# A change to a kernel

A Trainium2 kernel in Tile. Each change is traced through the code before it is run; then its result is given, and at the end why.

## The inputs

From the reference program:

~~~python
D_MODEL = 2048
BATCH = 1
SEQ = 256
DEPTH = 2
D_MIX = D_MODEL
EPS = 1e-6
SWA_HEAD_DIM = 64
SWA_HEADS = D_MIX // 2 // SWA_HEAD_DIM
SWA_KV_HEADS = 4
SWA_GROUP = SWA_HEADS // SWA_KV_HEADS
SWA_WIDTH = SWA_HEADS * SWA_HEAD_DIM
SWA_KV_WIDTH = SWA_KV_HEADS * SWA_HEAD_DIM
WINDOW = 128
ROT_DIM = SWA_HEAD_DIM // 4
ROPE_THETA = 500000.0
SG_WIDTH = D_MIX // 4
SG_GROUPS = 8
SG_GROUP_DIM = SG_WIDTH // SG_GROUPS
SG_CHUNK = 128
GLA_HEADS = 4
GLA_WIDTH = D_MIX // 4
GLA_DV = GLA_WIDTH // GLA_HEADS
GLA_DK = GLA_DV // 2
GLA_KEY_WIDTH = GLA_HEADS * GLA_DK
GLA_GATE_RANK = 16
GLA_GATE_TAU = 16.0
GLA_CHUNK = 64
IN_SIZES = (SWA_WIDTH, SWA_KV_WIDTH, SWA_KV_WIDTH,
            SG_WIDTH, SG_WIDTH,
            GLA_KEY_WIDTH, GLA_KEY_WIDTH, GLA_WIDTH,
            GLA_GATE_RANK,
            D_MIX)
IN_PROJ_WIDTH = SWA_WIDTH + 2 * SWA_KV_WIDTH + 2 * SG_WIDTH + 2 * GLA_KEY_WIDTH + GLA_WIDTH + GLA_GATE_RANK + D_MIX
CHUNK = 64
Q_BLOCK = 128
HA = 8
HB = 4
def setup_inputs(seed=0):
    out = dict(first_inputs(seed))
    for name, value in second_inputs(seed + 1).items():
        if name != "x":
            out[name + "_2"] = value
    return out
def setup_inputs(seed=0):
    import zlib
    import numpy as np
    out = dict(_drawn_inputs(seed))
    spreads = {}
    factors = {'swa_sinks': 7.861,
     'sg_ln_g': 6.328,
     'sg_ln_b': 8.0,
     'gla_b_gate': 3.141,
     'gla_norm_g': 2.973,
     'attn_norm_2': 3.655,
     'q_a_norm_2': 8.0,
     'kv_a_norm_2': 8.0,
     'lambda_q1_2': 7.929,
     'lambda_q2_2': 3.064,
     'lambda_k2_2': 3.648,
     'diff_subln_2': 5.616,
     'rel_bias_2': 7.268,
     'final_norm_2': 2.797}
    for name, (base, spread) in spreads.items():
        noise = np.random.default_rng([zlib.crc32(name.encode()), seed]).standard_normal(out[name].shape)
        drawn = base * np.exp(spread * noise) if base else spread * noise
        out[name] = __import__('jax').numpy.asarray(drawn.astype(out[name].dtype))
    for name, factor in factors.items():
        out[name] = (out[name] * factor).astype(out[name].dtype)
    return out
~~~

## The kernel

This version passes the check below. Parts that the changes do not touch are left out, as marked.

~~~python
import itertools
import math
from contextlib import ExitStack
import numpy as np
import concourse.bass as bass
import concourse.tile as tile
from concourse import mybir
from concourse._compat import with_exitstack
F32 = mybir.dt.float32
F32R = mybir.dt.float32r
I32 = mybir.dt.int32
U32 = mybir.dt.uint32
AF = mybir.ActivationFunctionType
ALU = mybir.AluOpType
AX = mybir.AxisListType
PSUM = bass.MemoryType.PSUM
ADD, SUB, MUL, MAX, MIN = ALU.add, ALU.subtract, ALU.mult, ALU.max, ALU.min
P = 128
S = 256
D = 2048
KT = D // P
DEPTH = 2
N1 = DEPTH
N2 = DEPTH
EPS = 1e-6
NEG = -1e30
DFF = 4 * D
C_ID, C_REV, C_ONE = 0, 128, 256
C_INV = 384
C_MISC = C_INV + 8
C_SWA = C_MISC + 8
C_CS = C_SWA + 256
C_LEV = C_CS + 128
C_CUM = C_LEV + 6 * 128
C_TAIL = C_CUM + 128
C_GM = C_TAIL + 128
C_MASK = C_GM + 7 * 128
C_MREV = C_MASK + 256
C_ALIBI = C_MREV + 256
C_END = C_ALIBI + 1024
# ... lines 41 to 87 left out
):
    nc = tc.nc
    V, A, PE, G = nc.vector, nc.scalar, nc.tensor, nc.gpsimd
    const = ctx.enter_context(tc.tile_pool(name="const", bufs=1))
    wp = ctx.enter_context(tc.tile_pool(name="wp", bufs=3))
    ring = ctx.enter_context(tc.tile_pool(name="ring", bufs=1))
    half = ctx.enter_context(tc.tile_pool(name="half", bufs=5))
    gacc = ctx.enter_context(tc.tile_pool(name="gacc", bufs=1))
    dr = ctx.enter_context(tc.tile_pool(name="dr", bufs=1, space=bass.MemoryType.DRAM))
    sm = ctx.enter_context(tc.tile_pool(name="sm", bufs=36))
    mm = ctx.enter_context(tc.tile_pool(name="mm", bufs=3, space=PSUM))
    aux = ctx.enter_context(tc.tile_pool(name="aux", bufs=4, space=PSUM))
    fin = ctx.enter_context(tc.tile_pool(name="fin", bufs=1, space=PSUM))
    uid = itertools.count()
    BUFS = {"act": 42, "pr": 6, "s": 4, "pT": 3, "y": 4, "k": 6}
    def tm(tag, shape=(P, 512), dt=F32):
        return ring.tile(list(shape), dt, tag=tag, bufs=BUFS[tag], name=f"{tag}{next(uid)}")
    def act_tile():
        return tm("act", (P, 2, S), F32R)
    def small(n=16):
        return sm.tile([P, 16], F32, tag="s", name=f"s{next(uid)}")[:, :n]
    def half_tile():
        return half.tile([P, S], F32, tag="h", name=f"h{next(uid)}")
    def gate_load(t, on):
        V.tensor_copy(out=t[0:1, 0:1], in_=on)
    def bank(pool=None, shape=(P, 512)):
        pool = pool or aux
        return pool.tile(list(shape), F32, tag="b", name=f"b{next(uid)}")
    C_RES = C_SWA
    cs = const.tile([P, C_RES], F32, name="cs")
# ... lines 118 to 122 left out
    junk = const.tile([P, 512], mybir.dt.bfloat16, name="junk")
    X = [[None] * 4 for _ in range(2)]
    def x_load(src, on=None):
        for n in range(4):
            for t in range(2):
                X[t][n] = tm("act")
                if on is not None:
                    gate_load(X[t][n], on)
                nc.sync.dma_start(out=X[t][n], in_=src[t * P:(t + 1) * P, n * 512:(n + 1) * 512])
    fm = const.tile([P, 3 * P], F32, name="fm")
    fmap = {}
    def fm_load(g, parts):
        st = tm("y")
        n = 0
        for names, ap in parts:
            r = ap.shape[0]
            (nc.sync if g == 0 else nc.gpsimd).dma_start(out=st[n:n + r, :P], in_=ap)
            for i, name in enumerate(names):
                fmap[name] = g * P + n + i * (r // len(names))
            n += r
        pb = bank()
        PE.transpose(pb[:, :n], st[:n, :P], ident[:n, :n])
        V.tensor_copy(out=fm[:, g * P:g * P + n], in_=pb[:, :n])
    def both(name, ap):
        return [(name, l) for l in range(DEPTH)], ap.rearrange("l (r p) -> (l r) p", p=P)
    fm_load(0, [(["c"], c.rearrange("l (r p) -> (l r) p", p=P))])
    def fill_fm():
        fm_load(1, [both("bmod", b_mod), both("gpre", g_pre)])
        fm_load(2, [both("gpost", g_post), both("an", attn_norm_2), both("mn", mlp_norm_2), both("qn", q_a_norm_2),
                    both("kvn", kv_a_norm_2)])
    def fv(name, k0=0, n=1):
        o = fmap[name] + k0
        return fm[:, o:o + n]
    sc = const.tile([P, KT], F32, name="sc")
    A.activation(out=sc, in_=fv("c", 0, KT), func=AF.Silu)
    sink_bc = const.tile([P, DEPTH, 16], F32, name="sink_bc")
    def gain_row(ap):
        o = const.tile([P, P], F32, tag="gain", name=f"gain{next(uid)}")
        nc.sync.dma_start(out=o, in_=ap.partition_broadcast(P))
        return o
    sgb = const.tile([P, DEPTH, 8], F32, name="sgb")
    def fill_vectors():
        nc.gpsimd.dma_start(out=sink_bc, in_=swa_sinks.partition_broadcast(P))
        for l in range(DEPTH):
            st = tm("y")
            nc.gpsimd.dma_start(out=st[:8, :P], in_=sg_b[l])
            pb = bank()
            PE.transpose(pb[:, :8], st[:8, :P], ident[:8, :8])
            V.tensor_copy(out=sgb[:, l, :], in_=pb[:, :8])
    lam_init = [0.8 - 0.6 * math.exp(-0.3 * l) for l in range(DEPTH)]
    neglam = const.tile([P, DEPTH], F32, name="neglam")
    def fill_lambda():
        lt = tm("y", (P, 4, DEPTH, 64))
        for i, v in enumerate((lambda_q1_2, lambda_k1_2, lambda_q2_2, lambda_k2_2)):
            nc.gpsimd.dma_start(out=lt[:, i], in_=v.partition_broadcast(P))
        lp = tm("y", (P, 2, DEPTH, 64))
        for i in range(2):
            V.tensor_tensor(out=lp[:, i], in0=lt[:, 2 * i], in1=lt[:, 2 * i + 1], op=MUL)
        ls = small(4)
        V.tensor_reduce(out=ls.rearrange("p (i l) -> p i l", i=2), in_=lp, axis=AX.X, op=ADD)
        le = small(4)
        A.activation(out=le, in_=ls, func=AF.Exp)
        V.tensor_tensor(out=neglam, in0=le[:, 2:4], in1=le[:, 0:2], op=SUB)
        for l in range(DEPTH):
            V.tensor_scalar(out=neglam[:, l:l + 1], in0=neglam[:, l:l + 1], scalar1=-lam_init[l],
                            scalar2=None, op0=ADD)
    def copy(eng, out, in_):
        if eng is A:
            A.copy(out=out, in_=in_)
        else:
            V.tensor_copy(out=out, in_=in_)
    def rstd(ss, n, width):
        a = small(width)
        V.tensor_scalar(out=a, in0=ss, scalar1=1.0 / n, scalar2=EPS, op0=MUL, op1=ADD)
        r = small(width)
        G.tensor_tensor(out=r, in0=a, in1=neghalf.to_broadcast([P, width]), op=ALU.pow)
        return r
    def put(dst, ps, scale=None):
        hi, lo = dst[:, 0, :], dst[:, 1, :]
        if scale is None:
            A.copy(out=hi, in_=ps)
            V.tensor_tensor(out=lo, in0=ps, in1=hi.bitcast(F32), op=SUB)
        else:
            A.activation(out=hi, in_=ps, func=AF.Copy, scale=scale)
            V.scalar_tensor_tensor(out=lo, in0=ps, scalar=scale, in1=hi.bitcast(F32), op0=MUL, op1=SUB)
    def put_sb(dst, full):
        hi, lo = dst[:, 0, :], dst[:, 1, :]
        A.copy(out=hi, in_=full)
        V.tensor_tensor(out=lo, in0=full, in1=hi.bitcast(F32), op=SUB)
    def raw_tile(tag="raw"):
        return wp.tile([P, 1024], F32, tag=tag, bufs={"raw": 5, "rawm": 2}[tag], name=f"{tag}{next(uid)}")
    def split(src, n):
        hi = wp.tile([P, 1024], F32R, tag="hi", name=f"hi{next(uid)}")
        lo = wp.tile([P, 1024], F32R, tag="lo", name=f"lo{next(uid)}")
        A.copy(out=hi[:, :n], in_=src)
        V.tensor_tensor(out=lo[:, :n], in0=src, in1=hi[:, :n].bitcast(F32), op=SUB)
        return hi, lo
    def w_unit(w, k0, n0, n):
        for k in range(k0, k0 + 4, 2):
            raw = raw_tile()
            nc.sync.dma_start(
                out=raw[:, :2 * n].rearrange("p (k n) -> p k n", k=2),
                in_=w[k * P:(k + 2) * P, n0:n0 + n].rearrange("(k p) n -> p k n", p=P))
            hi, lo = split(raw[:, :2 * n], 2 * n)
            yield (k, [(hi[:, j * n:(j + 1) * n], lo[:, j * n:(j + 1) * n]) for j in range(2)])
    def three(ps, xa, xb, wh, wl, first, last):
        PE.matmul(ps, lhsT=xa, rhs=wh, start=first, stop=False)
        PE.matmul(ps, lhsT=xa, rhs=wl, start=False, stop=False)
        PE.matmul(ps, lhsT=xb, rhs=wh, start=False, stop=last)
    bg = {"work": iter(()), "rate": 0.0, "due": 0.0}
    def background(gens, rate):
        bg.update(work=itertools.chain(*gens), rate=rate, due=0.0)
    def pump():
        bg["due"] += bg["rate"]
        while bg["due"] >= 1.0:
            bg["due"] -= 1.0
            next(bg["work"], None)
    def drain():
        for _ in bg["work"]:
            pass
    def gemm_chunk(w, xT, units, n0, n, after_unit=None):
        ps = [bank(mm) for _ in range(2)]
        for k0 in units:
            for kk, pairs in w_unit(w, k0, n0, n):
                for j, (wh, wl) in enumerate(pairs):
                    for t in range(2):
                        a = xT[kk + j]
                        three(ps[t][:, :n], a[:, 0, t * P:(t + 1) * P], a[:, 1, t * P:(t + 1) * P],
                              wh, wl, kk + j == units[0], kk + j == units[-1] + 3)
            if after_unit:
                after_unit()
        return [p[:, :n] for p in ps]
    def gemm(w, xT, units, chunks, evict, after_unit=None):
        for ci, (n0, n) in enumerate(chunks):
            ps = gemm_chunk(w, xT, units, n0, n, after_unit)
            for t in range(2):
                evict(ci, t, ps[t])
# ... lines 260 to 276 left out
    def turn(srcs, eng, m=None, tag="k"):
        pb = bank()
        for j, a in enumerate(srcs):
            if m is None:
                PE.transpose(pb[:, j * P:(j + 1) * P], a, ident)
            else:
                PE.matmul(pb[:, j * P:(j + 1) * P], lhsT=a, rhs=m, start=True, stop=True)
        o = tm(tag)
        copy(eng, o[:, :len(srcs) * P], pb[:, :len(srcs) * P])
        return o
    def y_turn(dst, ytm):
        for jj in range(0, 4, 2):
            pb = bank(shape=(P, 2, S))
            for j in range(2):
                for t in range(2):
                    PE.transpose(pb[:, j, t * P:(t + 1) * P], ytm[t][:, (jj + j) * P:(jj + j + 1) * P], ident)
            for j in range(2):
                put(dst[jj + j], pb[:, j, :])
    ssx = {}
    def x_done(t, n):
        if n == 0:
            ssx[t] = small(4)
        j = junk
        A.activation(out=j, in_=X[t][n], func=AF.Square, accum_out=ssx[t][:, n:n + 1])
    def x_rstd(t):
        a = small(1)
        V.tensor_reduce(out=a, in_=ssx[t], axis=AX.X, op=ADD)
        return rstd(a, D, 1)
    rope = const.tile([P, 2, 2, 16], F32, name="rope")
    def pieces(v):
        o, rest = [], v
        for _ in range(2):
            e = math.floor(math.log2(rest))
            q = math.floor(rest / 2.0 ** (e - 11)) * 2.0 ** (e - 11)
            o.append(q)
            rest -= q
        return o + [float(np.float32(rest))]
    magic = 1.5 * 2.0 ** 23
    def nearest(src, period):
        k = small(16)
        V.tensor_scalar(out=k, in0=src, scalar1=1.0 / period, scalar2=magic, op0=MUL, op1=ADD)
        V.tensor_scalar(out=k, in0=k, scalar1=-magic, scalar2=None, op0=ADD)
        return k
    def take(src, k, piece):
        V.scalar_tensor_tensor(out=src, in0=k, scalar=-piece, in1=src, op0=MUL, op1=ADD)
    def fill_rope():
        pi_ = tm("y", (2, P), I32)
        nc.gpsimd.dma_start(out=pi_, in_=positions.rearrange("o (t p) -> (o t) p", p=P))
        pf = tm("y", (2, P), F32)
        V.tensor_copy(out=pf, in_=pi_)
        pb = bank()
        PE.transpose(pb[:, :2], pf, ident[:2, :2])
        ps2 = small(2)
        V.tensor_copy(out=ps2, in_=pb[:, :2])
        ang = small(16)
        for t in range(2):
            V.tensor_scalar(out=ang[:, 8 * t:8 * t + 8], in0=cs[:, C_INV:C_INV + 8], scalar1=ps2[:, t:t + 1],
                            scalar2=None, op0=MUL)
        big, two = pieces(2048 * math.pi), pieces(2 * math.pi)
        k1 = nearest(ang, 2048 * math.pi)
        take(ang, k1, big[0])
        take(ang, k1, big[1])
        k2 = nearest(ang, 2 * math.pi)
        take(ang, k2, two[0])
        take(ang, k2, two[1])
        take(ang, k1, big[2])
        take(ang, k2, two[2])
        k3 = nearest(ang, 2 * math.pi)
        for q in two:
            take(ang, k3, q)
        lim = 3.1415925
        V.tensor_scalar(out=ang, in0=ang, scalar1=lim, scalar2=-lim, op0=MIN, op1=MAX)
        sn = small(16)
        A.activation(out=sn, in_=ang, func=AF.Sin)
        ab = small(16)
        V.scalar_tensor_tensor(out=ab, in0=ang, scalar=-1.0, in1=ang, op0=MUL, op1=MAX)
        V.tensor_scalar(out=ab, in0=ab, scalar1=-1.0, scalar2=math.pi / 2, op0=MUL, op1=ADD)
        cn = small(16)
        A.activation(out=cn, in_=ab, func=AF.Sin)
        for t in range(2):
            for j in range(2):
                V.tensor_copy(out=rope[:, t, 0, 8 * j:8 * j + 8], in_=cn[:, 8 * t:8 * t + 8])
            V.tensor_scalar(out=rope[:, t, 1, 0:8], in0=sn[:, 8 * t:8 * t + 8], scalar1=-1.0, scalar2=None, op0=MUL)
            V.tensor_copy(out=rope[:, t, 1, 8:16], in_=sn[:, 8 * t:8 * t + 8])
    def rotate(buf, nh, cos2, sin2, hf):
        m1 = half_tile() if nh * 2 * hf <= S else tm("s")
        m2 = half_tile() if nh * 2 * hf <= S else tm("y")
        a = m1[:, :nh * 2 * hf].rearrange("p (h d) -> p h d", h=nh)
        b = m2[:, :nh * 2 * hf].rearrange("p (h d) -> p h d", h=nh)
        V.tensor_tensor(out=a, in0=buf, in1=cos2.unsqueeze(1).to_broadcast([P, nh, 2 * hf]), op=MUL)
        V.tensor_tensor(out=b[:, :, :hf], in0=buf[:, :, hf:],
                        in1=sin2[:, :hf].unsqueeze(1).to_broadcast([P, nh, hf]), op=MUL)
        V.tensor_tensor(out=b[:, :, hf:], in0=buf[:, :, :hf],
                        in1=sin2[:, hf:].unsqueeze(1).to_broadcast([P, nh, hf]), op=MUL)
        V.tensor_tensor(out=buf, in0=a, in1=b, op=ADD)
    mod = {}
    def gemv(l, part, k0, nk, eng, tag):
        if (l, part) not in mod:
            mod[l, part] = const.tile([P, KT], F32, name=f"mod{l}_{part}")
# ... lines 376 to 379 left out
        acc = gacc.tile([P, 1024], F32, tag="gacc", name=f"gacc{next(uid)}")[:, :n]
        for u in range(0, KT, per):
# ... lines 382 to 391 left out
            if u + per == KT:
# ... lines 393 to 397 left out
                if part == 1:
                    V.scalar_tensor_tensor(out=o, in0=o, scalar=1.0, in1=fv(("gpre", l), k0, nk), op0=ADD, op1=MUL)
                elif part == 2:
                    V.tensor_tensor(out=o, in0=o, in1=fv(("gpost", l), k0, nk), op=MUL)
            yield
# ... lines 403 to 444 left out
    def gla(l, qk, vg, cg, zs, yT):
# ... lines 446 to 451 left out
        gate_up = half.tile([17, S], F32, tag="h", name=f"gate_up{l}")
# ... lines 453 to 479 left out
        def decay(lv):
            eb = bank()
            for t in range(2):
                for hp in range(2):
                    PE.matmul(eb[:, blocks[2 * t + hp]], lhsT=la[:, t, hp * P:(hp + 1) * P],
                              rhs=gc[lv // 4][:, (lv % 4) * P:(lv % 4 + 1) * P], start=True, stop=True)
            e = tm("s", (P, 516))[:, :512]
            A.activation(out=e, in_=eb, func=AF.Exp)
            return e
# ... lines 489 to 522 left out
        for c_ in range(3):
            t, ci = divmod(c_, 2)
            r = slice(ci * 64, (ci + 1) * 64)
            new = half.tile([P, 2, P], F32, tag="st", bufs=3, name=f"st{next(uid)}")
# ... lines 527 to 618 left out
    def block1(l, phases, split_k, order, prepare, need_gate):
# ... lines 620 to 625 left out
        rb = const.tile([P, S], F32, tag="rb", name=f"rb{l}")
        V.tensor_copy(out=rb, in_=pb[:, :S])
        hT, yT, val = {}, {}, {}
        def ytiles(k0, n):
            for k in range(k0, k0 + n):
                yT[k] = act_tile()
        def home(name, t):
            if (name, t) not in val:
                val[name, t] = small(16) if name == "cg" else tm("pr" if name == "kv" else "act")
            return val[name, t]
        def places(name, t, ps):
            if name == "v0":
                return [("v", home("v", t)[:, :264], ps)]
            if name == "v1":
                return [("v", home("v", t)[:, 264:], ps[:, :248]), ("cg", home("cg", t), ps[:, 248:])]
            return [(name, home(name, t), ps)]
        def finish(name, t, src):
# ... lines 643 to 649 left out
            for nm, o, a in places(name, t, src):
                if src is val.get((name, t)):
                    a = o
                if name[0] == "z":
                    A.activation(out=o, in_=a, func=AF.Silu)
                elif name[0] == "s":
                    A.activation(out=o, in_=a, func=AF.Gelu_apprx_tanh)
                elif a is not o:
                    A.copy(out=o, in_=a)
                if name == "kv":
# ... lines 660 to 675 left out
        def get(name):
            return [val[name, t] for t in range(2)]
        def mix(name):
            zs = [[val[f"z{j}", t] for j in range(4)] for t in range(2)]
            if name == "SWA":
                ytiles(0, 8)
                swa(l, [get("q0"), get("q1")], get("kv"), zs, yT)
            elif name == "GLA":
                ytiles(12, 4)
                gla(l, get("qk"), get("v"), get("cg"), zs, yT)
# ... lines 686 to 695 left out
        for p, units in enumerate(phases):
# ... lines 697 to 700 left out
            for name in order:
                if name in CH1:
                    if split_k is None or name in split_k:
                        project(name, units, p == 0, end)
                    elif end:
                        project(name, sum(phases, ()), True, True)
                elif end:
                    mix(name)
        x_load(x[0] if l == 0 else spill, val["sv", 1][0:1, 0:1])
# ... lines 710 to 721 left out
        def ev_o(ci, t, ps):
            A.activation(out=junk, in_=ps, func=AF.Square, accum_out=sso[t][:, ci:ci + 1])
            o = tm("act")
            outs[t][ci] = o
            V.tensor_tensor(out=o, in0=ps, in1=ggb[ci], op=MUL)
# ... lines 727 to 739 left out
    def x_turn(n, gname, dst):
        for jj in range(0, 4, 2):
            pb = bank(shape=(P, 2, S))
            for j in range(2):
                kt = 4 * n + jj + j
                for t in range(2):
                    PE.transpose(pb[:, j, t * P:(t + 1) * P], X[t][n][:, (jj + j) * P:(jj + j + 1) * P], ident)
            for j in range(2):
                kt = 4 * n + jj + j
                dst[kt] = act_tile()
                put(dst[kt], pb[:, j, :], scale=fv(gname, kt))
# ... lines 751 to 776 left out
    def block2(l, xT, r):
# ... lines 778 to 780 left out
        def ev_p0(ci, t, ps):
            o = tm("pr")
            p0[t][ci] = o
            A.activation(out=o[:, :288], in_=ps, func=AF.Copy, scale=r[t])
# ... lines 785 to 840 left out
                for i in range(2):
                    qn[4 * hf + 2 * h2 + i] = o[:, i, :]
            for t in range(2):
                pb = bank()
                for k in range(3):
                    hi, lo = (w[:, :768].rearrange("p (h c) -> p h c", h=4)[:, :, P:192] for w in parts[k])
                    three(pb[:, :256], cT[k][:, 0, t * P:(t + 1) * P], cT[k][:, 1, t * P:(t + 1) * P],
                          hi, lo, k == 0, k == 2)
                copy(A, qr[t][:, hf * 256:(hf + 1) * 256], pb[:, :256])
        kn, vv = {}, [[None, None], [None, None]]
        for hf in range(2):
            raw = raw_tile()
            nc.sync.dma_start(out=raw, in_=w_ukv_2[l, :, hf * 1024:(hf + 1) * 1024])
            hi, lo = split(raw, 1024)
            for h2 in range(2):
                pb = bank(shape=(P, 2, S))
                for i in range(2):
                    o = (2 * h2 + i) * 256
                    PE.matmul(pb[:, i, :], lhsT=hi[:, o:o + P], rhs=cT[3][:, 0, :], start=True, stop=False)
                    PE.matmul(pb[:, i, :], lhsT=hi[:, o:o + P], rhs=cT[3][:, 1, :], start=False, stop=False)
                    PE.matmul(pb[:, i, :], lhsT=lo[:, o:o + P], rhs=cT[3][:, 0, :], start=False, stop=True)
                o = tm("act", (P, 2, S))
                copy(A, o, pb)
                for i in range(2):
                    kn[4 * hf + 2 * h2 + i] = o[:, i, :]
            for t in range(2):
                pb = bank()
                vh, vl = (w.rearrange("p (h c) -> p h c", h=4)[:, :, P:256] for w in (hi, lo))
                three(pb, cT[3][:, 0, t * P:(t + 1) * P], cT[3][:, 1, t * P:(t + 1) * P], vh, vl, True, True)
                vv[t][hf] = tm("act")
                copy(A, vv[t][hf], pb)
        qrT = []
        for t in range(2):
            rotate(qr[t].rearrange("p (h d) -> p h d", h=8), 8, rope2[t][:, :64], rope2[t][:, 64:], 32)
            qrT.append(turn([qr[t][:, j * P:(j + 1) * P] for j in range(4)], A))
        def score_a(t, h, o, nk):
            PE.matmul(o, lhsT=qn[h][:, t * P:(t + 1) * P], rhs=kn[h][:, :nk], start=True, stop=False)
            PE.matmul(o, lhsT=qrT[t][:, (h // 2) * P:(h // 2 + 1) * P], rhs=krz[:, h % 2, :nk],
                      start=False, stop=True)
        def bias_a(t, h, nh):
            nk = P * (t + 1)
            return [(slice(0, nh), msk[:, S - nk:S].unsqueeze(1).to_broadcast([P, nh, nk]))]
        attend(8, score_a, bias_a, 192 ** -0.5, lambda b, h: vv[b][h // 4][:, (h % 4) * P:(h % 4 + 1) * P], mix)
        pr = [[None] * 3 for _ in range(2)]
        def ev_p(ci, t, ps):
            pr[t][ci] = tm("pr")
            A.activation(out=pr[t][ci], in_=ps, func=AF.Copy, scale=r[t])
        gemm(w_in_2[l], xT, units, [(576 + 512 * j, 512) for j in range(3)], ev_p)
        qT = [turn([pr[t][0][:, h * P:(h + 1) * P] for h in range(4)], A) for t in range(2)]
        kT = [turn([pr[t][1][:, h * P:(h + 1) * P] for h in range(4)], A) for t in range(2)]
        vb = [pr[t][2] for t in range(2)]
        ali = [tm("act", (P, 2, S)) for _ in range(2)]
        for i in range(2):
            gate_load(ali[i][:, 0, :], vb[1][0:1, 0:1])
            nc.sync.dma_start(out=ali[i], in_=cst[:, C_ALIBI + 512 * i:C_ALIBI + 512 * (i + 1)].rearrange(
                "p (a b) -> p a b", a=2))
        sub = gain_row(diff_subln_2[l])
        V.tensor_scalar(out=sub, in0=sub, scalar1=1.0 - lam_init[l], scalar2=None, op0=MUL)
        ys = []
        for t in range(2):
            nk = P * (t + 1)
            per = 4 // (t + 1)
            ob = bank()
            for h0 in range(0, 4, per):
                sbs = [bank(), bank()]
                for i in range(per):
                    for b in range(t + 1):
                        for n in range(2):
                            o = (i * (t + 1) + b) * P
                            PE.matmul(sbs[n][:, o:o + P],
                                      lhsT=qT[t][n * 64:(n + 1) * 64, (h0 + i) * P:(h0 + i + 1) * P],
                                      rhs=kT[b][n * 64:(n + 1) * 64, (h0 + i) * P:(h0 + i + 1) * P],
                                      start=True, stop=True)
                ev = []
                for n in range(2):
                    bias = [(slice(i, i + 2), ali[(h0 + i) // 2][:, :, S - nk:]) for i in range(0, per, 2)]
                    ev.append(softmax(sbs[n][:, :per * nk].rearrange("p (h k) -> p h k", h=per), per, nk, bias, 0.125))
                (e0, r0), (e1, r1) = ev
                V.tensor_scalar(out=r1, in0=r1, scalar1=neglam[:, l:l + 1], scalar2=None, op0=MUL)
                for i in range(per):
                    V.tensor_scalar(out=e1[:, i, :], in0=e1[:, i, :], scalar1=r1[:, i:i + 1], scalar2=None, op0=MUL)
                    V.scalar_tensor_tensor(out=e0[:, i, :], in0=e0[:, i, :], scalar=r0[:, i:i + 1],
                                           in1=e1[:, i, :], op0=MUL, op1=ADD)
                pT = turn([e0[:, i, b * P:(b + 1) * P] for i in range(per) for b in range(t + 1)], A, tag="pT")
                for i in range(per):
                    for b in range(t + 1):
                        o = (i * (t + 1) + b) * P
                        PE.matmul(ob[:, (h0 + i) * P:(h0 + i + 1) * P], lhsT=pT[:, o:o + P],
                                  rhs=vb[b][:, (h0 + i) * P:(h0 + i + 1) * P], start=(b == 0), stop=(b == t))
            ys.append(head_norm([ob[:, h * P:(h + 1) * P] for h in range(4)], sub))
        for j in range(4):
            mix[8 + j] = act_tile()
        y_turn([mix[8 + j] for j in range(4)], ys)
        pr = [[None] * 3 for _ in range(2)]
        gemm(w_in_2[l], xT, units, [(2112 + 512 * j, 512) for j in range(3)], ev_p)
        qT = [turn([pr[t][0][:, h * P:(h + 1) * P] for h in range(4)], A, rev) for t in range(2)]
        kT = [turn([pr[t][1][:, h * P:(h + 1) * P] for h in range(4)], A) for t in range(2)]
        vc = [pr[t][2] for t in range(2)]
        rb = [tm("act") for _ in range(3)]
        srcs = [(0, 0, 4, 0), (1, 0, 2, 1), (1, 2, 2, 2)]
        for t, h0, nh, i in srcs:
            nk = P * (t + 1)
            gate_load(rb[i], vc[1][0:1, 0:1])
            v = rb[i].rearrange("p (h k) -> p h k", h=nh)
            nc.sync.dma_start(out=v, in_=bass.AP(rel_rev_2.tensor, (l * 4 + h0) * 384 + 129 - P * t,
                                                 [[1, P], [384, nh], [1, nk]]))
            V.tensor_tensor(out=v, in0=v, in1=msk[:, 512 - nk:512].unsqueeze(1).to_broadcast([P, nh, nk]), op=ADD)
        def score_c(t, h, o, nk):
            for b in range(t + 1):
                PE.matmul(o[:, b * P:(b + 1) * P], lhsT=qT[t][:, h * P:(h + 1) * P], rhs=kT[b][:, h * P:(h + 1) * P],
                          start=True, stop=True)
        def bias_c(t, h, nh):
            i = 0 if t == 0 else 1 + h // 2
            return [(slice(0, nh), rb[i].rearrange("p (h k) -> p h k", h=nh))]
        mc = {}
        attend(4, score_c, bias_c, 128 ** -0.5, lambda b, h: vc[b][:, h * P:(h + 1) * P], mc, m=rev)
        for h in range(4):
            mix[12 + h] = mc[h]
        mT = {}
        def ev_o(ci, t, ps):
            xc = X[t][ci]
            V.tensor_tensor(out=xc, in0=ps, in1=xc, op=ADD)
            x_done(t, ci)
            if t == 1:
                x_turn(ci, ("mn", l), mT)
        gemm(w_o_2[l], mix, units, [(512 * j, 512) for j in range(4)], ev_o)
        r2 = []
        for t in range(2):
            a = x_rstd(t)
            b = small(1)
            V.tensor_tensor(out=b, in0=a, in1=a, op=MUL)
            r2.append(b)
        hT = {}
        nT = {}
        def up(qd):
            for g in range(2):
                ps = [bank(aux if g % 2 else mm if f < 3 else fin) for f in range(4)]
                for u in range(4):
                    for kk, pairs in w_unit(w_up_2[l], 4 * u, qd * 1024 + g * 512, 512):
                        for f in range(4):
                            for j, (wh, wl) in enumerate(pairs):
                                a = mT[kk + j]
                                PE.matmul(ps[f], lhsT=wh[:, f * P:(f + 1) * P], rhs=a.rearrange("p a b -> p (a b)"),
                                          start=(kk + j == 0), stop=False)
                                PE.matmul(ps[f][:, S:], lhsT=wl[:, f * P:(f + 1) * P], rhs=a[:, 0, :],
                                          start=False, stop=(kk + j == KT - 1))
                for f in range(4):
                    b = half_tile()
                    A.copy(out=b, in_=ps[f][:, S:])
                    s = half_tile()
                    V.tensor_tensor(out=s, in0=ps[f][:, :S], in1=b, op=ADD)
                    s2 = half_tile()
                    V.scalar_tensor_tensor(out=s2, in0=s, scalar=0.0, in1=s, op0=MAX, op1=MUL)
                    k = qd * 8 + g * 4 + f
                    hT[k] = act_tile()
                    put_sb(hT[k], s2)
        def down(qd):
            def ev(ci, t, ps):
                xc = X[t][ci]
                V.scalar_tensor_tensor(out=xc, in0=ps, scalar=r2[t], in1=xc, op0=MUL, op1=ADD)
                if qd == 7:
                    x_done(t, ci)
                    if t == 1 and l + 1 < N2:
                        x_turn(ci, ("an", l + 1), nT)
            gemm(w_down_2[l], hT, tuple(range(qd * 8, qd * 8 + 8, 4)), [(512 * j, 512) for j in range(4)], ev)
        up(0)
        for qd in range(1, 8):
            up(qd)
            down(qd - 1)
        down(7)
        return nT
    def small2(t):
        o = rope2_t[t]
        return o
    rope2_c = const.tile([P, 2, 128], F32, name="rope2")
    rope2_t = [rope2_c[:, t, :] for t in range(2)]
    def fill_rope2():
        rp = tm("y")
        nc.gpsimd.dma_start(out=rp[:, :128], in_=cst[:, C_CS:C_CS + 128])
        for t in range(2):
            co, si = rp[:, 64 * t:64 * t + 32], rp[:, 64 * t + 32:64 * t + 64]
            V.tensor_copy(out=rope2_t[t][:, 0:32], in_=co)
            V.tensor_copy(out=rope2_t[t][:, 32:64], in_=co)
            V.tensor_scalar(out=rope2_t[t][:, 64:96], in0=si, scalar1=-1.0, scalar2=None, op0=MUL)
            V.tensor_copy(out=rope2_t[t][:, 96:128], in_=si)
    spill = dr.tile([S, D], F32, name="spill")
    def mods(l, part, *ranges, eng=V, tag="rawm"):
        return [gemv(l, part, k0, nk, eng, tag) for k0, nk in ranges]
    def run(gens):
        for g in gens:
            for _ in g:
                pass
    ORDER = ["q0", "q1", "kv", "z0", "z1", "SWA", "qk", "v0", "v1", "z2", "z3", "GLA", "su", "sv", "SG"]
    def prepare0(p):
        drain()
        if p == 0:
            background(mods(0, 1, (4, 4)) + mods(0, 0, (4, 4)), 16 / 12)
        elif p == 1:
            fill_rope()
            fill_vectors()
            background(mods(0, 1, (8, 8)) + mods(0, 0, (8, 8)), 32 / 12)
        else:
            background(mods(0, 2, (0, 8), (8, 8)) + mods(1, 1, (0, 8)) + mods(1, 0, (0, 8)), 64 / 40)
    def prepare1(p):
        drain()
        if p == 0:
            background(mods(1, 1, (8, 8)) + mods(1, 0, (8, 8)), 32 / 8)
        else:
            background(mods(1, 2, (0, 8), (8, 8)), 32 / 44)
    fill_fm()
    run(mods(0, 1, (0, 4), tag="raw"))
    x_load(x[0])
    for n in range(4):
        for t in range(2):
            x_done(t, n)
    run(mods(0, 0, (0, 4), tag="raw"))
    mask1 = const.tile([P, 512], F32, tag="mask", name="mask1")[:, :S]
    nc.gpsimd.dma_start(out=mask1, in_=cst[:, C_SWA:C_SWA + S])
    if N1:
        block1(0, [(0,), (4,), (8, 12)], None, ORDER, prepare0, lambda: None)
    if N1 > 1:
        block1(1, [(0, 4), (8, 12)], ("z0", "z1", "z2", "z3"), ["z0", "z1", "z2", "z3"] + [n for n in ORDER if n[0] != "z"],
               prepare1, drain)
    if N2:
        fill_lambda()
        fill_rope2()
        msk = const.tile([P, 512], F32, tag="mask", name="msk")
        nc.sync.dma_start(out=msk, in_=cst[:, C_MASK:C_MASK + 512])
        xT = {}
        for n in range(4):
            x_turn(n, ("an", 0), xT)
        for l in range(N2):
            r = [x_rstd(t) for t in range(2)]
            xT = block2(l, xT, r)
        r = [x_rstd(t) for t in range(2)]
        for n in range(4):
            fb = tm("y")
            nc.sync.dma_start(out=fb, in_=final_norm_2[n * 512:(n + 1) * 512].partition_broadcast(P))
            for t in range(2):
                o = tm("s")
                V.scalar_tensor_tensor(out=o, in0=X[t][n], scalar=r[t], in1=fb, op0=MUL, op1=MUL)
                nc.sync.dma_start(out=out[0, t * P:(t + 1) * P, n * 512:(n + 1) * 512], in_=o)
    else:
        for t in range(2):
            for n in range(4):
                nc.sync.dma_start(out=out[0, t * P:(t + 1) * P, n * 512:(n + 1) * 512], in_=X[t][n])
_INS = ['x', 'c', 'positions', 'w_mod', 'b_mod', 'g_pre', 'g_post', 'w_in', 'w_out', 'swa_sinks', 'sg_w', 'sg_b',
        'sg_ln_g', 'sg_ln_b', 'gla_w_gate_up', 'gla_b_gate', 'gla_norm_g', 'attn_norm_2', 'w_in_2', 'q_a_norm_2',
        'kv_a_norm_2', 'w_uq_2', 'w_ukv_2', 'lambda_q1_2', 'lambda_k1_2', 'lambda_q2_2', 'lambda_k2_2',
        'diff_subln_2', 'rel_bias_2', 'w_o_2', 'mlp_norm_2', 'w_up_2', 'w_down_2', 'final_norm_2']
_OUTS = [((1, S, D), 'float32')]
def _layout(name, a):
    if name == 'rel_bias_2':
        a = np.concatenate([a[..., ::-1], np.repeat(a[..., :1], 64, axis=-1)], axis=-1)
    return np.ascontiguousarray(a)
def kernel(**inputs):
    import concourse.bacc as _bacc
    from concourse.bass_utils import run_bass_kernel_spmd as _run
    nc = _bacc.Bacc("TRN2", target_bir_lowering=False, num_devices=1)
    arrays, args = {}, []
    named = [(n, _layout(n, np.asarray(inputs[n]))) for n in _INS] + [('cst', _constants())]
    for name, a in named:
        arrays[f"in_{name}_dram"] = a
        args.append(nc.dram_tensor(f"in_{name}_dram", a.shape, mybir.dt.from_np(a.dtype), kind="ExternalInput").ap())
    for i, (shape, dtype) in enumerate(_OUTS):
        dt = mybir.dt.from_np(np.dtype(dtype))
        args.append(nc.dram_tensor(f"out_{i}_dram", shape, dt, kind="ExternalOutput").ap())
    with tile.TileContext(nc) as tc:
        kernel_body(tc, *args)
    r = _run(nc, [arrays], core_ids=[0])
    return r.results[0]["out_0_dram"]
~~~

## The check

Each version is built for the chip and then run in the instruction-level simulator with its race detector on. The run must end, and the outputs must be finite and agree with the reference within bounds. A version can fail by a data race, a semaphore race, a deadlock, NaN or inf, wrong values, a read of memory that it has not written, or a refusal by the build. The simulator fills memory that was never written with NaN and refuses most reads of bytes that still belong to an earlier tile. Tile gives a tile its slot at its first write; tiles of one tag take their slots in the order in which the code first writes them, while other ready work may be reordered; a deadlock over slots is found when the kernel is built. The race detector takes semaphore waits and drains, with what follows from them, as order. Queue order serves between TensorE's matmuls and transposes, except in the row-tile case below; on another engine it does not order a compute instruction's write after an earlier compute instruction's read, whatever the distance. It also counts as data races, when nothing orders them, two engines on one PSUM bank and 32-partition quadrant, reads included; two matmuls from different row tiles of one tiling mode into one bank and quadrant; and two Pool instructions in which different Q7 cores both read or both write the same 16 partitions, the cores being counted from each operand's start partition. A wait on an engine's compute instruction covers its earlier compute instructions. Most reads of SBUF or PSUM bytes last written under another tensor's name are refused, padding included.

## Change 1, to the kernel above

~~~diff
--- before.py
+++ after.py
@@ -1038,13 +1038,15 @@
         elif p == 1:
             fill_rope()
             fill_vectors()
-            background(mods(0, 1, (8, 8)) + mods(0, 0, (8, 8)), 32 / 12)
+            background(mods(0, 1, (8, 4)) + mods(0, 0, (8, 4)), 16 / 12)
+        elif p == 2:
+            background(mods(0, 1, (12, 4)) + mods(0, 0, (12, 4)), 16 / 12)
         else:
-            background(mods(0, 2, (0, 8), (8, 8)) + mods(1, 1, (0, 8)) + mods(1, 0, (0, 8)), 64 / 40)
+            background(mods(0, 2, (0, 8), (8, 8)) + mods(1, 1, (0, 8)) + mods(1, 0, (0, 8)), 64 / 28)
     def prepare1(p):
         drain()
         if p == 0:
-            background(mods(1, 1, (8, 8)) + mods(1, 0, (8, 8)), 32 / 8)
+            background(mods(1, 1, (8, 8)) + mods(1, 0, (8, 8)), 32 / 24)
         else:
             background(mods(1, 2, (0, 8), (8, 8)), 32 / 44)
     fill_fm()
@@ -1057,9 +1059,9 @@
     mask1 = const.tile([P, 512], F32, tag="mask", name="mask1")[:, :S]
     nc.gpsimd.dma_start(out=mask1, in_=cst[:, C_SWA:C_SWA + S])
     if N1:
-        block1(0, [(0,), (4,), (8, 12)], None, ORDER, prepare0, lambda: None)
+        block1(0, [(0,), (4,), (8,), (12,)], None, ORDER, prepare0, lambda: None)
     if N1 > 1:
-        block1(1, [(0, 4), (8, 12)], ("z0", "z1", "z2", "z3"), ["z0", "z1", "z2", "z3"] + [n for n in ORDER if n[0] != "z"],
+        block1(1, [(0, 4), (8, 12)], None, ["z0", "z1", "z2", "z3"] + [n for n in ORDER if n[0] != "z"],
                prepare1, drain)
     if N2:
         fill_lambda()
~~~

### Trace

1. The diff, hunk by hunk.
 - `prepare0`: p == 1 now queues columns 8..11 of parts 1 and 0 (16/12). The new p == 2 queues columns 12..15. The last phase keeps its 64 steps, with rate 64/40 becoming 64/28. It touches `mod[0, *]`, tag `rawm` and `gacc`.
 - `prepare1`: p == 0 rate 32/8 becomes 32/24.
 - `block1(0, ...)`: phases (0,), (4,), (8, 12) become (0,), (4,), (8,), (12,).
 - `block1(1, ...)`: `split_k` changes from the four z names to None. It touches tags `act`, `pr` and the `small` tiles for cg.

2. Do the columns for each phase of layer 0 exist in time? `prepare0` begins with `drain()` and then queues the next phase's columns: p=0 queues 4..7, p=1 queues 8..11, p=2 queues 12..15. The first call of phase 3 is `prepare0(3)`, whose `drain()` exhausts 12..15. make_hT and the place of the call are left out, but the passing pattern (p=0 queues 4..7, used by phase 1) fits. `fv(("gpre", 0), 12, 4)` ends at column 16 of its field. This closes for parts 0 and 1.

3. Slots of `act` in layer 1. `home` gives q0, q1, z0..z3, qk, v, su, sv: 10 names by 2 = 20 tiles, and kv takes 2 of the 6 `pr`. In phase 0, X has 8, hT for (0, 4) has 8 and the values 20: 36 of 42. In phase 1, at most 4 X tiles, 8 hT and 20 values: 32. At SWA, X is consumed and the 4 q have been copied into `pr`: 8 + 16 + 8 yT = 32. Before the change, whole-K projections kept all 16 hT with 8 z: 24, plus 8 yT, also 32. The peak stays within the 42 on these counts. Temporaries inside swa and gla are left out.

4. Accumulation in layer 1: `project(name, units, p == 0, end)` runs for (0, 4) as first, then (8, 12) as last. `three` starts a PSUM group with `kk + j == units[0]` and ends with `units[-1] + 3`, so each partial is a closed group: start at 0, stop at 7; start at 8, stop at 15. `project` must add the held partial; it is left out, yet layer 0 takes this path with the same names. cg holds 2 of 36 `small` tiles for longer. No new PSUM bank is taken.

5. Step counts of the background. With nk=4 the constants 16/12 for two generators mean 8 steps each; with nk=8, 32/12 for two means 16 each. One pump per unit and name gives 12 names by 1 unit = 12, matching 16/12; the old 32/8 matches 4 z names by 2 units. The old 64/40 is 24 pumps in the last phase plus 16 in the output product; the new 64/28 is 12 plus 16.

6. Which of those 64 steps has a consumer before the next `drain()`? The first 32 are `mods(0, 2, (0, 8), (8, 8))`, the gate of layer 0. Each generator writes its columns only under `if u + per == KT`, so columns 8..15 of `mod[0, 2]` arrive at step 32. The reader is `in1=ggb[ci]` in `ev_o`. For layer 0 `need_gate` is `lambda: None`, so nothing forces the queue to finish.

7. By hand, old: 24 pumps at 1.6 give 38.4, so 38 steps issued when the phases end. 38 ≥ 32, and the gate is complete.
 New: 12 pumps at 64/28 = 2.2857. The first pump issues 2, the sixth reaches 13 (13.71), the twelfth reaches 27 (27.43). Step 16 writes columns 0..7; step 32 is not issued. Five steps are missing.

8. Is `ggb` built before the output product? Its construction stands in the left-out lines between `x_load(...)` and `def ev_o`. The printed `ev_o` indexes `ggb[ci]` directly and builds nothing, and layer 1 passes `drain` as `need_gate`, which is useful where the whole gate is wanted at one place. If it is built there, columns 8..15 of `mod[0, 2]` are read in program order ahead of their first write, and Tile can make no RAW edge to a later write. If it were built lazily, chunk 0 would come after 16 pumps (36.57, so 36 steps) and would be safe.

9. Layer 1's gate: 24 pumps at 32/44 give 17 of 32 steps, but `need_gate` is `drain`, which issues the rest. The layer 0 remainder is drained by `prepare1(0)` at the latest, and `prepare1(1)` drains columns 8..15 of parts 1 and 0. These close.

10. Weighing: slots, phase columns and accumulation hold on printed lines. The shortened last phase leaves layer 0's gate at 27 of the 32 steps, with no drain. The likely first failure is a read of `mod[0, 2]` columns 8..15 never written, which the simulator holds as NaN. It is certain on every schedule if `ggb` is built ahead of the product; the remaining doubt is the left-out construction.

Verdict before the run: it reads memory that it has not written, or goes out of bounds (chance of passing: 27 in 100).

### Result

The version read memory that it had not written, or went out of bounds.

~~~text
RuntimeError: Attempt to read data for sbuf tensor mod0_2_2167 (id: 402) accessed memory that's uninitialized
~~~

## Trying a fix

Steps 6 to 8 found this: the message's `mod0_2_2167` is `mod[0, 2]`, with 27 of 32 steps issued. A repair must complete the gate before its read; `need_gate` marks that point, whereas a higher rate rests on the count of pumps. Layer 1 already passes `drain`.

~~~diff
--- before.py
+++ after.py
@@ -1060,5 +1060,5 @@
     nc.gpsimd.dma_start(out=mask1, in_=cst[:, C_SWA:C_SWA + S])
     if N1:
-        block1(0, [(0,), (4,), (8,), (12,)], None, ORDER, prepare0, lambda: None)
+        block1(0, [(0,), (4,), (8,), (12,)], None, ORDER, prepare0, drain)
     if N1 > 1:
         block1(1, [(0, 4), (8, 12)], None, ["z0", "z1", "z2", "z3"] + [n for n in ORDER if n[0] != "z"],
~~~

`drain` issues the 37 outstanding steps at the gate, so both halves of `mod[0, 2]` are written first; `gacc` and `rawm` keep their order and no tile is added. The call's place is left out, but layer 1 relies on it with 17 of 32 steps paced. The remaining risk is a second fault hidden by the first, above all in layer 1, whose split projections have not yet run. Chance of passing: 85 in 100.

The patched version passed the check.

The run confirms that issuing the gate's steps at `need_gate` closes the fault; the patched version was not run on a chip. The place of that call was a guess at left-out lines. The fault is cured, but of the 37 steps issued there only 5 belong to the gate. The other 32, layer 1's columns, give up their spread over the output product. The final rate in `prepare0` was another place to mend.

## Why change 1 failed

The deciding rule is the pump arithmetic in the code: the columns of an eight-column generator exist once its sixteenth step has been issued, and Tile takes dependencies from traced accesses. The passing kernel had no drain there either; its 24 pumps at 64/40 protected the gate with 38 steps. A chip would take whatever SBUF held as columns 8..15 of the gate and could give wrong output (not run).

The trace in hindsight. The prediction before the run was right, and by the real cause. Step 7 decided it. Recounted: 12 × 64/28 = 27.43, 24 × 64/40 = 38.4, 24 × 32/44 = 17.45.

Step 8 rested on left-out lines: whether `ggb` is built before the output product. The failing run fits the early construction, since a lazy one would have found 36 steps issued. Step 5's pump count also leaned on the unseen `project`, and the patched version does not test it, because `drain` finishes the gate whatever the count.

The slots of step 3 suffice in the build, and the partial sums of step 4 hold for the simulator, in the patched version, which keeps both changes and passes. No second fault showed.

To carry over. When a change shortens a phase that pumps background work at a fixed rate, multiply the new pump count by the rate and compare the whole steps issued with the step that writes each value read before the next drain.
